# A change to a kernel

A Trainium2 kernel in Tile. Each change is traced through the code before it is run; then its result is given, and at the end why.

## The inputs

From the reference program:

~~~python
D_MODEL = 1024
BATCH = 1
SEQ = 1024
DEPTH = 2
GRID_W = 64
CTX_LEN = 256
N_MIXERS = 2
EXPAND = 2
D_INNER = EXPAND * D_MODEL
HG_HEAD_DIM = 128
HG_HEADS = D_INNER // HG_HEAD_DIM
HG_CHUNK = 32
N_HG_LAYERS = (DEPTH + 1) // 2
MLA_NOPE_DIM = 128
MLA_ROPE_DIM = 64
MLA_V_DIM = 128
MLA_HEADS = D_INNER // MLA_V_DIM
MLA_Q_RANK = D_MODEL // 4
MLA_KV_RANK = D_MODEL // 8
MLA_SCALE = (MLA_NOPE_DIM + MLA_ROPE_DIM) ** -0.5
N_MLA_LAYERS = DEPTH // 2
ROPE_THETA = 10000.0
ROPE_AXIS_DIM = MLA_ROPE_DIM // 2
Q_BLOCK = 128
NORM_EPS = 1e-6
kernel_name = "hybrid_hgrn2_mla_dit_trunk"
_drawn_inputs = setup_inputs
def setup_inputs(seed: int = 0) -> dict:
    key = jax.random.key(seed)
    ks = jax.random.split(key, 20)
    f32 = jnp.float32
    def w(k, shape, fan_in):
        return jax.random.normal(k, shape, f32) * fan_in ** -0.5
    def gain(k, shape):
        return 1.0 + 0.1 * jax.random.normal(k, shape, f32)
    mla_in = MLA_Q_RANK + MLA_KV_RANK + MLA_ROPE_DIM + D_INNER
    return {
        "x": jax.random.normal(ks[0], (BATCH, SEQ, D_MODEL), f32),
        "c": jax.random.normal(ks[1], (BATCH, D_MODEL), f32),
        "ctx": jax.random.normal(ks[2], (BATCH, CTX_LEN, D_MODEL), f32),
        "c_ctx": jax.random.normal(ks[3], (D_MODEL,), f32),
        "ada_w": w(ks[4], (DEPTH, D_MODEL, 3 * D_MODEL), D_MODEL),
        "ada_b": 0.02 * jax.random.normal(ks[5], (DEPTH, 3 * D_MODEL), f32),
        "norm_pre": gain(ks[6], (DEPTH, D_MODEL)),
        "norm_post": gain(ks[7], (DEPTH, D_MODEL)),
        "hg_w_in": w(ks[8], (N_HG_LAYERS, D_MODEL, 5 * D_INNER), D_MODEL),
        "hg_lb_logits": jax.random.normal(ks[9], (N_HG_LAYERS, 2, D_INNER), f32),
        "hg_o_norm": gain(ks[10], (N_HG_LAYERS, HG_HEAD_DIM)),
        "hg_w_out": w(ks[11], (N_HG_LAYERS, D_INNER, D_MODEL), D_INNER),
        "mla_w_in": w(ks[12], (N_MLA_LAYERS, D_MODEL, mla_in), D_MODEL),
        "mla_qa_norm": gain(ks[13], (N_MLA_LAYERS, MLA_Q_RANK)),
        "mla_w_qb": w(ks[14], (N_MLA_LAYERS, MLA_Q_RANK, MLA_HEADS * (MLA_NOPE_DIM + MLA_ROPE_DIM)), MLA_Q_RANK),
        "mla_kva_norm": gain(ks[15], (N_MLA_LAYERS, MLA_KV_RANK)),
        "mla_w_kvb": w(ks[16], (N_MLA_LAYERS, MLA_KV_RANK, MLA_HEADS * (MLA_NOPE_DIM + MLA_V_DIM)), MLA_KV_RANK),
        "mla_w_out": w(ks[17], (N_MLA_LAYERS, D_INNER, D_MODEL), D_INNER),
    }
def setup_inputs(seed=0):
    import zlib
    import numpy as np
    out = dict(_drawn_inputs(seed))
    spreads = {}
    factors = {'mla_qa_norm': 4.019}
    for name, (base, spread) in spreads.items():
        noise = np.random.default_rng([zlib.crc32(name.encode()), seed]).standard_normal(out[name].shape)
        drawn = base * np.exp(spread * noise) if base else spread * noise
        out[name] = __import__('jax').numpy.asarray(drawn.astype(out[name].dtype))
    for name, factor in factors.items():
        out[name] = (out[name] * factor).astype(out[name].dtype)
    return out
~~~

## The kernel

This version passes the check below. Parts that the changes do not touch are left out, as marked.

~~~python
from contextlib import ExitStack
from itertools import chain
import numpy as np
import concourse.bass as bass
import concourse.tile as tile
from concourse import mybir
F32 = mybir.dt.float32
F32R = mybir.dt.float32r
U8 = mybir.dt.uint8
AF = mybir.ActivationFunctionType
ALU = mybir.AluOpType
AX = mybir.AxisListType
PSUM = bass.MemoryType.PSUM
DRAM = bass.MemoryType.DRAM
P = 128
EPS = 1e-6
ROPE = 64
KVR = 128
QR = 256
def v32(ap):
    return ap.bitcast(F32)
def sub(base, off, dims):
    return bass.AP(
        tensor=base.tensor,
        offset=base.offset + off,
        ap=[list(base.ap[0])] + [list(d) for d in dims],
    )
class Net:
    def __init__(self, ctx, tc, a, dims):
        self.ctx, self.tc, self.nc, self.a = ctx, tc, tc.nc, a
        self.D, self.NH, self.NC, self.NL = dims
        self.KT = self.D // P
        self.NT = self.NC + self.NL
        self.DI = self.NH * P
        self.groups = [
            (g, min(4, self.NT - g)) for g in range(0, self.NT, 4)
        ]
        self.uid = 0
        self.qgs = [(b, min(4, self.NL - b)) for b in range(0, self.NL, 4)]
    def t(self, pool, shape, dt, tag, **kw):
        self.uid += 1
        return pool.tile(shape, dt, tag=tag, name=f"{tag}_{self.uid}", **kw)
# ... lines 43 to 58 left out
    def col(self, name):
        off, shape = VEC[name]
        n = int(np.prod(shape))
        v = self.vec[:, off : off + n]
        return v
    def rsq(self, pool, ss, n, width):
        nc = self.nc
        m = self.t(pool, [P, width], F32, "rsq_m")
        nc.gpsimd.tensor_scalar(m, ss, 1.0 / n, EPS, ALU.mult, ALU.add)
        nc.gpsimd.tensor_tensor(m, m, self.nhalf[:, :width], ALU.pow)
        return m
# ... lines 70 to 85 left out
    def silu_rows(self, pool, pp):
        nc, t, D, KT = self.nc, self.t, self.D, self.KT
        rows = []
        for s in range(2):
            r = t(pool, [P, D], F32, f"silu{s}")
            for h in range(0, KT, 4):
                n = min(4, KT - h)
                ps = t(pp, [P, 512], F32, "go"[s])
                nc.scalar.copy(r[:, h * P : (h + n) * P], self.spread(ps, self.csil[:, h : h + n, s]))
            rows.append(r)
        return rows
    def load_mask(self):
        nc = self.nc
        raw = self.t(self.wpool, [P, 5, P], F32, "raw")
        nc.sync.dma_start(raw, self.a["mask"])
        nc.vector.tensor_copy(self.mask, raw)
    def ada_tile(self, pool, wtag, rows, layer, n, streams):
        nc, t = self.nc, self.t
        w = t(pool, [P, self.D], F32, wtag)
        nc.sync.dma_start(w, self.a["ada_wT"][layer, n * P : (n + 1) * P, :])
        for i, s in enumerate(streams):
            dst = w if i == len(streams) - 1 else t(self.wpool, [P, self.D], F32, "raw")
            nc.vector.scalar_tensor_tensor(
                dst, w, 1.0, rows[s], ALU.mult, ALU.mult,
                accum_out=self.mod[:, layer, s, n : n + 1],
            )
    def ada_fix(self, layer, part, s):
        nc, KT = self.nc, self.KT
        v = lambda name: self.col(name).rearrange("p (l n) -> p l n", l=2)[:, layer]
        m = self.mod[:, layer, s, part * KT : (part + 1) * KT]
        nc.vector.tensor_add(m, m, v("ada_b")[:, part * KT : (part + 1) * KT])
        if part == 1:
            nc.vector.scalar_tensor_tensor(
                self.gain[:, layer, s], m, 1.0, v("norm_pre"), ALU.add, ALU.mult
            )
        if part == 2:
            nc.vector.tensor_mul(m, m, v("norm_post"))
    def ada_load(self, pool, k):
        for part in range(2):
            w = self.t(pool, [P, self.KT, P], F32, "adap" if (part, k) in ADA_PE else "ada")
            if (part, k) in ADA_PE:
                src = self.a["ada_nat"][part, k]
            else:
                n = part * self.KT + k
                src = self.a["ada_wT"][0, n * P : (n + 1) * P, :].rearrange("p (k c) -> p k c", c=P)
            self.nc.sync.dma_start(w, src)
            self.adas[part, k] = w
# ... lines 133 to 155 left out
    def silu_cols(self, pool):
        nc, t, KT = self.nc, self.t, self.KT
        cv = self.col("cvec").rearrange("p (s k) -> p k s", s=2)
        sg = t(pool, [P, KT, 2], F32, "csig")
        self.csil = t(pool, [P, KT, 2], F32, "csil")
        nc.scalar.activation(sg, cv, AF.Sigmoid)
        nc.vector.tensor_mul(self.csil, cv, sg)
        self.adas = {}
        self.bias1 = t(pool, [P, 2 * KT], F32, "bias1")
        nc.gpsimd.tensor_copy(self.bias1[:, :KT], self.col("ada_b")[:, :KT])
        nc.gpsimd.tensor_scalar(self.bias1[:, KT:], self.col("ada_b")[:, KT : 2 * KT], 1.0, None, ALU.add)
    def spread(self, ps, cols):
        n = cols.shape[1]
        for j in range(n):
            c = cols[:, j : j + 1].broadcast_to([P, P])
            self.nc.tensor.matmul(ps[:, j * P : (j + 1) * P], c, self.ident, start=True, stop=True)
        return ps[:, : n * P]
    def gate_row(self, pp, ptag, out, layer, s):
        KT = self.KT
        for h in range(0, KT, 4):
            n = min(4, KT - h)
            ps = self.t(pp, [P, 512], F32, ptag)
            row = self.spread(ps, self.mod[:, layer, s, 2 * KT + h : 2 * KT + h + n])
            self.nc.scalar.copy(out[:, h * P : (h + n) * P], row)
            yield
    def stream(self, tok):
        return 0 if tok < self.NC else 1
    def split(self, hi, lo, src, scale=None, eng=None):
        nc = self.nc
        if scale is not None:
            nc.scalar.activation(hi, src, AF.Copy, scale=scale)
            nc.vector.scalar_tensor_tensor(lo, src, scale, v32(hi), ALU.mult, ALU.subtract)
            return
        nc.scalar.copy(hi, src)
        (eng or nc.vector).tensor_tensor(lo, src, v32(hi), ALU.subtract)
# ... lines 191 to 227 left out
    def hidden(self, pool, pp, ptag, layer, g, xs, hh, hl, tag="h32", jtag="sqj", act=False, jpool=None):
        self.hidden_stats(pool, g, xs, jtag, act, jpool)
        for k in range(self.KT):
            self.hidden_k(pool, pp, ptag, layer, g, xs, hh, hl, k, tag, act)
    def mm3(self, ps, lh, ll, rh, rl, first, last):
        mm = self.nc.tensor.matmul
        mm(ps, lh, rh, start=first, stop=False)
        mm(ps, ll, rh, start=False, stop=False)
        mm(ps, lh, rl, start=False, stop=last)
    def pair(self, pool, shape, tag):
        lo = self.t(pool, shape, F32R, tag + "l")
        hi = self.t(pool, shape, F32R, tag + "h")
        return hi, lo
    def split_part(self, hi, lo, src, k):
        n = min(self.KT - k, max(1, self.KT // 2))
        sl = slice(k, k + n)
        raw = self.t(self.early, [P, n, P], F32, "wr")
        self.nc.sync.dma_start(raw, src[:, sl])
        self.split(hi[:, sl], lo[:, sl], raw)
    def load_split(self, pool, src, shape, tag, raws=None, eng=None):
        nc = self.nc
        hi, lo = self.pair(pool, shape, tag)
        step = max(1, 1024 // int(np.prod(shape[2:])))
        for k in range(0, shape[1], step):
            sl = slice(k, min(k + step, shape[1]))
            raw = self.t(raws or self.wpool, [P, sl.stop - k] + shape[2:], F32, "raw")
            nc.sync.dma_start(raw, src[:, sl])
            self.split(hi[:, sl], lo[:, sl], raw, eng=eng)
        return hi, lo
    def gates(self, h, m, ps, G, st, pool):
# ... lines 258 to 268 left out
        else:
            d = m - 1
            T, K = st["T"], st["K"]
# ... lines 272 to 294 left out
    def products(self, pp, st, G, lhs, rhs, lev):
# ... lines 296 to 301 left out
        A = st["A"]
# ... lines 303 to 305 left out
        elif lev >= 5:
            B = 1 << lev
# ... lines 308 to 312 left out
    def put(self, A, p3, lev):
        self.nc.vector.copy_predicated(A, self.mask[:, lev].unsqueeze(1).broadcast_to(list(A.shape)), p3)
# ... lines 315 to 330 left out
    def pair_products(self, pp, st, G, hi, lo):
        ps = self.t(pp, [P, 512], F32, "lv")
        parts = [(i, x) for i in range(2) for x in (hi, lo)]
        for n, (i, x) in enumerate(parts):
            self.nc.tensor.matmul(ps[:, :G], self.parity[:, i], x[:, i], start=n == 0, stop=n == 3)
        self.put(st["A"], ps[:, :G].rearrange("p (c t) -> p c t", t=P), 0)
    def levels(self, pool, pp, st, G):
# ... lines 338 to 340 left out
        XK, YK = st["K"][:, 0], st["K"][:, 1]
        XQ, YQ = st["QX"][:], st["QY"][:]
        T = st["T"]
        for lev in range(7):
            B = 1 << lev
            L = G // B
# ... lines 347 to 352 left out
            NK = t(pool, [P, G], F32, "KX") if lev < 6 else st["K"][:, 0]
            NQ = t(pool, [P, G], F32, f"QF{G}" if lev == 6 else "QX")
# ... lines 355 to 382 left out
            T = T2
            XK, XQ = NK[:] if lev < 6 else NK, NQ[:]
        st["KF"], st["KB"], st["QF"], st["QB"], st["T7"] = XK, YK, XQ, YQ, T
    def states(self, pool, pp, st, g, V, US):
        nc, t = self.nc, self.t
        c0, n = g
        NC, NT = self.NC, self.NT
# ... lines 390 to 414 left out
    def recur(self, sts, US):
        nc = self.nc
        NC, NT = self.NC, self.NT
# ... lines 418 to 432 left out
    def readout(self, h, pool, pp, st, g, V, Z, US, prev, yT):
# ... lines 434 to 446 left out
        for j in range(n):
            junk = t(pool, [P, P], mybir.dt.bfloat16, "ojunk")
            nc.scalar.activation(
                junk, o[:, j * P : (j + 1) * P], AF.Square, accum_out=ss[:, j : j + 1]
            )
        r = self.rsq(pool, ss[:, :n], P, n)
        on = t(pool, [P, 512], F32, "ev")
# ... lines 454 to 462 left out
    def load_qfb(self, wpool, h):
        return [
            self.load_split(wpool, self.a["w_qfbz"][h, :, m], [P, self.KT, P], "w")
            for m in range(3)
        ]
    def feed(self, pss, wq, g, hh, hl, k):
        sl = slice(g[0] * P, (g[0] + g[1]) * P)
        for ps, (wh, wl) in zip(pss, wq):
            self.mm3(ps, wh[:, k], wl[:, k], hh[:, k, sl], hl[:, k, sl], k == 0, k == self.KT - 1)
# ... lines 472 to 490 left out
    def hgrn(self, pool, wpool, pp, hh, hl, yT, wq0, ps0, side, late):
        nc, t, KT, a = self.nc, self.t, self.KT, self.a
        for h in range(self.NH):
            wq = wq0 if h == 0 else self.load_qfb(wpool, h)
            sts = []
            for c0, n in self.groups:
                G = n * P
# ... lines 498 to 515 left out
            V = V2[:, :, h % 2]
            wz = self.load_split(wpool, a["w_qfbz"][h, :, 3], [P, KT, P], "w")
            Z = t(pool, [P, self.NT * P], F32, "Z")
# ... lines 519 to 525 left out
            US = t(pool, [P, 2, self.NT, P], F32, "US")
# ... lines 527 to 532 left out
    def op_load(self, ypool, w, yT, k, tiles, keep=None, raws=None):
        nc, t, D = self.nc, self.t, self.D
        if keep is None:
            W = self.load_split(self.wpool, w[k], [P, 2, D // 2], "w", raws)
        elif k in keep:
            W = keep[k]
        else:
            own = len(keep) > W_BUFS["wl"]
            W = keep[k] = self.load_split(
# ... lines 542 to 550 left out
    def op_mm(self, acc, ld, j, k, first=None, last=None, only=(0, 1)):
        wh, wl, hi, lo = ld
        N = min(self.D, 512)
        first, last = k == 0 if first is None else first, k == self.NH - 1 if last is None else last
        sl = slice(j * P, (j + 1) * P)
        for b, ps in enumerate(acc):
            if b in only:
                bl = slice(b * N, (b + 1) * N)
                self.mm3(ps[:, :N], hi[:, sl], lo[:, sl], wh[:, bl], wl[:, bl], first, last)
    def op_run(self, groups, load, accs, done):
        NH = self.NH
        live = {}
# ... lines 563 to 580 left out
    def post_rms(self, pool, pss):
        nc, t = self.nc, self.t
        nb = len(pss)
        N = min(self.D, 512)
# ... lines 585 to 594 left out
    def post_out(self, pool, pss, x, gate, out):
        nc, t = self.nc, self.t
        N = min(self.D, 512)
        bls = [slice(b * N, (b + 1) * N) for b in range(len(pss))]
        r = self.post_rms(pool, pss)
        ys = []
        for ps, bl in zip(pss, bls):
            ys.append(t(pool, [P, 512], F32, "py"))
            nc.vector.tensor_tensor(ys[-1][:, :N], ps[:, :N], gate[:, bl], ALU.mult)
        for y, bl in zip(ys, bls):
            nc.vector.scalar_tensor_tensor(x[:, bl], y[:, :N], r[:, 0:1], x[:, bl], ALU.mult, ALU.add)
            nc.sync.dma_start(out[:, bl], x[:, bl])
    def post(self, pool, pss, x, gate, eng):
        nc, t = self.nc, self.t
        N = min(self.D, 512)
        r = self.post_rms(pool, pss)
        for b, ps in enumerate(pss):
            bl = slice(b * N, (b + 1) * N)
            y = t(pool, [P, 512], F32, "py")
            nc.vector.scalar_tensor_tensor(y[:, :N], ps[:, :N], r[:, 0:1], gate[:, bl], ALU.mult, ALU.mult)
            eng.tensor_tensor(x[:, bl], x[:, bl], y[:, :N], ALU.add)
# ... lines 616 to 676 left out
    def mla_rope(self, pool, zpool, pp, kp, a, st, qrD):
        nc, t, NL, NH = self.nc, self.t, self.NL, self.NH
        W = NH * ROPE
        N = min(512, W)
# ... lines 681 to 726 left out
    def attn_prep(self, pool, pp, a, st, qrD, zT, h, box):
        nc, t, NL = self.nc, self.t, self.NL
        LQ = NL * P
        wk = t(pool, [P, 4 * P], F32, "wk")
# ... lines 731 to 736 left out
        wv = t(pool, [P, P], F32, "wv32")
        wvh = t(pool, [P, P], F32R, "wvh")
        wvl = t(pool, [P, P], F32R, "wvl")
        nc.scalar.activation(wv, wk[:, 3 * P :], AF.Copy, scale=self.col("kva_norm"))
        self.split(wvh, wvl, wv)
        ps = t(pp, [P, 512], F32, G_TAG)
        for k in range(2):
# ... lines 744 to 773 left out
        for b, n in self.qgs:
# ... lines 775 to 779 left out
            yield
        box[h] = (qah, qal) + box["pair"][h % 2] + (wvh, wvl, z)
    def attn_scores(self, pool, pp, st, box, h, b, n, cell):
        nc, t, NT = self.nc, self.t, self.NT
        mm = nc.tensor.matmul
        N = n * P
# ... lines 786 to 789 left out
        sc = []
        m2 = t(pool, [P, 2, N], F32, "m2")
        for e in range(nb):
            m = min(2, NT - 2 * e)
# ... lines 794 to 799 left out
            sc.append((m, s))
            with self.tc.high_priority(offset=AT_PRIO):
                if e:
                    nc.vector.tensor_tensor(m2[:, :m], m2[:, :m], s[:, :m], ALU.max)
                else:
                    nc.vector.tensor_copy(m2[:, :m], s[:, :m])
            if e < nb - 1:
                yield
        mt = t(pp, [P, 2, 2 * P], F32, "mt")
        mf = m2[:, 0]
        with self.tc.high_priority(offset=AT_PRIO):
            if NT > 1:
                mf = t(pool, [P, N], F32, "mf")
                nc.vector.tensor_tensor(mf, m2[:, 0], m2[:, 1], ALU.max)
        yield
        for j in range(n):
            nc.tensor.transpose(mt[:, 0, j * P : (j + 1) * P], mf[:, j * P : (j + 1) * P], self.ident)
        mr = t(pool, [P, n], F32R, "mr")
        with self.tc.high_priority(offset=AT_PRIO):
            nc.vector.tensor_reduce(mr, mt[:, 0, :N].rearrange("p (j k) -> p j k", k=P), AX.X, ALU.max)
        yield
        for j in range(n):
            mm(
                mt[:, 1, j * P : (j + 1) * P], mr[:, j : j + 1].broadcast_to([P, P]), self.identr,
                start=True, stop=True,
            )
        with self.tc.high_priority(offset=AT_PRIO):
            nc.scalar.activation(rl[64:65, js], mt[64:65, 1, :N], AF.Copy, scale=-1.0)
        yield
        ps = []
        for e, (m, s) in enumerate(sc):
# ... lines 831 to 833 left out
            p = t(pool, [P, 2, N], F32, "p")
            with self.tc.high_priority(offset=EXP_PRIO):
                nc.scalar.activation(p[:, :m], s[:, :m], AF.Exp)
            ps.append((m, p))
# ... lines 838 to 841 left out
        if len(whole) > 1:
            l2 = t(pool, [P, 2, N], F32, "l2")
            add(l2, whole[0], whole[1], ALU.add)
            for p in whole[2:]:
                add(l2, l2, p, ALU.add)
        else:
            l2 = whole[0] if whole else None
        if l2 is not None:
            add(l, l2[:, 0], l2[:, 1], ALU.add)
        if ps[-1][0] == 1:
            last = ps[-1][1][:, 0]
            if l2 is None:
                nc.gpsimd.tensor_copy(l, last)
            else:
                add(l, l, last, ALU.add)
        cell["l"] = l
    def attn_split(self, pool, n, cell):
        if not cell or not cell["ps"]:
            return
        m, p = cell["ps"].pop(0)
        ph = self.t(pool, [P, 2, n * P], F32R, "ph")
        pl = self.t(pool, [P, 2, n * P], F32R, "pl")
        self.split(ph[:, :m], pl[:, :m], p[:, :m])
        cell["parts"].append((m, ph, pl))
    def attn_values(self, pool, pp, st, box, h, b, n, u, cell, yT):
        nc, t, NT = self.nc, self.t, self.NT
        N = n * P
        wvh, wvl, z = box[h][4:]
        acc = self.pv[:, u % 2]
        k = 0
        for m, ph, pl in cell["parts"]:
# ... lines 873 to 875 left out
            yield
        oh = t(pool, [P, N], F32R, "oh")
        ol = t(pool, [P, N], F32R, "ol")
        o32 = t(pool, [P, N], F32, "o32")
        nc.scalar.copy(o32, acc[:, :N])
        nc.scalar.copy(oh, o32)
        nc.gpsimd.tensor_tensor(ol, o32, v32(oh), ALU.subtract)
        yield
        ps = t(pp, [P, 512], F32, G_TAG)
        for j in range(n):
            nc.tensor.matmul(
                ps[:, 2 * P + j : 2 * P + j + 1], cell["l"][:, j * P : (j + 1) * P], self.ones, start=True, stop=True
            )
        self.mm3(ps[:, :N], wvh, wvl, oh, ol, True, True)
        rc = t(pool, [P, n], F32, "rc")
        nc.vector.reciprocal(rc, ps[:, 2 * P : 2 * P + n])
        row = self.lD[u : u + 1, :N]
        nc.sync.dma_start(row.rearrange("o (j p) -> p (o j)", p=P), rc)
        rb = t(pool, [P, N], F32, "rb")
        nc.sync.dma_start(rb, row.broadcast_to([P, N]))
        y = t(pool, [P, N], F32, "ya")
        nc.vector.tensor_tensor(y, ps[:, :N], z[:, b * P : b * P + N], ALU.mult)
        nc.gpsimd.tensor_tensor(y, y, rb, ALU.mult)
        nc.sync.dma_start(yT[h][:, b * P : b * P + N], y)
    def attend(self, pool, pp, a, st, qrD, zT, yT, box, tail):
        NL, NH = self.NL, self.NH
        self.pv = self.t(pp, [P, 2, 2 * P], F32, "pv")
        units = [(h, b, min(2, NL - b)) for h in range(NH) for b in range(0, NL, 2)]
        nb = -(-self.NT // 2)
        per = -(-NL // 2)
        prep = {}
        for h in range(1, NH):
            prep[h] = self.attn_prep(pool, pp, a, st, qrD, zT, h, box)
        low, old, was = None, None, None
        for u in range(len(units) + 1):
            cur, nxt, new, cell = None, None, None, None
            if u < len(units):
                h, b, n = units[u]
                cell = {}
                cur = self.attn_scores(pool, pp, st, box, h, b, n, cell)
                new = self.attn_values(pool, pp, st, box, h, b, n, u, cell, yT)
                nxt = prep.get(u // per + 1)
            for e in range(nb):
                if cur:
                    next(cur)
                elif e % 2 == 0:
                    next(tail, None)
                if was:
                    self.attn_split(pool, units[u - 1][2], was)
                if nxt and e in PREP_AT:
                    next(nxt, None)
            if nxt and u % per == per - 1:
                for _ in nxt:
                    pass
            for e in range(nb):
                if low:
                    next(low)
                if cur and e in MAX_AT:
                    next(cur)
            if low:
                next(low)
            if old:
                next(old, None)
            if cur:
                next(cur, None)
            old, low, was = low, new, cell
        next(tail, None)
        next(old, None)
        for _ in tail:
            pass
VEC = {}
def vec_layout(D, NH):
    KT = D // P
# ... lines 949 to 963 left out
def body(tc, a, out, dims):
    D, NH, NC, NL = dims
    NT = NC + NL
    with ExitStack() as ctx:
        net = Net(ctx, tc, a, dims)
        nc, t = net.nc, net.t
        cpool = ctx.enter_context(tc.tile_pool(name="cpool", bufs=1, reuse_waits="tile"))
        dpool = ctx.enter_context(tc.tile_pool(name="dpool", bufs=1, space=DRAM))
# ... lines 972 to 978 left out
        def load_x(x, tk):
            src = a["ctx"][tk * P : (tk + 1) * P] if tk < NC else a["x"][(tk - NC) * P : (tk - NC + 1) * P]
            nc.sync.dma_start(x, src)
        TP = lambda st_, name, bufs, **kw: st_.enter_context(
            tc.tile_pool(name=name, bufs=bufs, reuse_waits="tile", **kw)
        )
        wpool = Bufs(TP(ctx, "wpool", 1), W_BUFS)
        net.wpool = wpool
        hctx = ExitStack()
        hpool = TP(hctx, "hpool", 1)
        hshape = [P, net.KT, NT * P]
        hh, hl = t(hpool, hshape, F32R, "hh"), t(hpool, hshape, F32R, "hl")
        rctx = ExitStack()
        rpool = TP(rctx, "rpool", 1, side="right")
        gctx, p2 = ExitStack(), ExitStack()
        ga = TP(gctx, "hga", 2, space=PSUM)
        pp = Split(ga, {"g", "lv"}, TP(p2, "hgb", 2, space=PSUM))
        with ExitStack() as c1:
            pool = Bufs(TP(c1, "start", 1), START_BUFS)
            net.early = pool
            net.silu_cols(pool)
            g0, g1, rest = net.groups[0], net.groups[1:2], net.groups[2:]
            AH = min(5, net.KT)
            net.ada_load(pool, 0)
            rows = net.silu_rows(rpool, pp)
            xs = [t(pool, [P, D], F32, "x") for _ in range(g0[1])]
            for j, x in enumerate(xs):
                load_x(x, j)
            net.ada_load(pool, 1)
            net.bounds(pool)
            net.hidden_stats(pool, g0, xs)
            wq0 = [net.pair(wpool, [P, net.KT, P], "w") for m in range(3)]
            def part(i):
                for m, (hi, lo) in enumerate(wq0):
                    net.split_part(hi, lo, a["w_qfbz"][0, :, m], i)
            part(0)
            for k in range(2, AH):
                net.ada_load(pool, k)
            if net.KT > 1:
                part(net.KT // 2)
            ps0 = [[t(pp, [P, 512], F32, tag)[:, : g0[1] * P] for tag in ("g", "g", "o")]]
            xb = []
            for k in range(net.KT):
                if k + AH < net.KT:
                    net.ada_load(pool, k + AH)
                elif k + AH == net.KT:
                    for g in g1:
                        for j in range(g[1]):
                            xb.append(t(pool, [P, D], F32, ("ada", "adap")[j % 2]))
                            load_x(xb[-1], g[0] + j)
                for part in (1, 0):
                    net.ada_first(pool, pp, "lv", rows, part, k)
                net.hidden_k(pool, pp, "tp", 0, g0, xs, hh, hl, k, act=True)
                net.feed(ps0[0], wq0, g0, hh, hl, k)
                if k == max(0, net.KT - 3):
                    for g in g1:
                        net.hidden_stats(pool, g, xb)
            net.load_mask()
            for g in g1:
                ps0.append([t(pp, [P, 512], F32, tag)[:, : g[1] * P] for tag in B_TAGS])
                for k in range(net.KT):
                    net.hidden_k(pool, pp, "tp", 0, g, xb, hh, hl, k)
                    net.feed(ps0[1], wq0, g, hh, hl, k)
        todo = [(0, 2 * net.KT + k, (0, 1)) for k in range(net.KT)]
        todo += [(1, k, (0, 1)) for k in range(2 * net.KT)]
        todo += [(1, 2 * net.KT + k, (1,)) for k in range(net.KT)]
        yctx = ExitStack()
        with ExitStack() as c2:
            pool = Bufs(TP(c2, "hg", 1), HG_BUFS)
            share = -(-len(todo) // max(1, NH - 2))
            gates, rowgen = [], iter(())
            def side(h):
                nonlocal rowgen
                for layer, n, streams in todo[max(0, h - 1) * share : h * share]:
                    net.ada_tile(wpool, "raw", rows, layer, n, streams)
                if gates:
                    next(rowgen, None)
                elif h * share >= len(todo):
                    for layer, part, s in ((0, 2, 0), (0, 2, 1), (1, 0, 0), (1, 0, 1), (1, 1, 0), (1, 1, 1), (1, 2, 1)):
                        net.ada_fix(layer, part, s)
                    rctx.close()
                    gpool = TP(yctx, "gate", 1, side="right")
                    for s in range(2):
                        gates.append(t(gpool, [P, D], F32, f"gate{s}"))
                    rowgen = chain(*(net.gate_row(pp, "tp", gates[s], 0, s) for s in range(2)))
            def late():
                for g in rest:
                    x2 = t(pool, [P, g[1], D], F32, "US")
                    xs = [x2[:, j] for j in range(g[1])]
                    for j, x in enumerate(xs):
                        load_x(x, g[0] + j)
                    net.hidden(pool, pp, "tp", 0, g, xs, hh, hl, "ev", "raw", False, wpool)
            net.hgrn(pool, wpool, pp, hh, hl, yT0, wq0, ps0, side, late)
            for _ in rowgen:
                pass
            opg = [[0, 1]] + [list(range(i, min(i + 3, NT))) for i in range(2, NT, 3)]
            carve = Carve([t(hpool, hshape, F32R, tag) for tag in ("hh", "hl")])
            acc0 = [[t(ga, [P, 512], F32, tag) for _ in range(-(-D // 512))] for tag in ("g", "lv")]
            for k in range(NH):
                ld = net.op_load(carve, a["w_o"], yT0, k, opg[0])
                for j in range(2):
                    net.op_mm(acc0[j], ld, j, k)
        p2.close()
        zctx = ExitStack()
        zpool = TP(zctx, "zpool", 2)
        with ExitStack() as c3:
            pyp = Bufs(TP(c3, "py", 1), PY_BUFS)
            pool = Bufs(TP(c3, "po", 1), PO_BUFS)
            ob = TP(c3, "opb", 2, space=PSUM)
            xs = []
            hid = []
            def settle():
                for g, xs in hid:
                    net.hidden(pool, ga, "g", 1, (g[0], len(g)), xs, hh, hl, act=True)
                hid.clear()
            lead = min(PRE, NH - 3)
            def load(g, k):
                nonlocal hh, hl
                pre = g == opg[1] and k < lead
                if g == opg[1] and k == lead + 2:
                    hh, hl = t(hpool, hshape, F32R, "hh"), t(hpool, hshape, F32R, "hl")
                    settle()
                return net.op_load(carve if pre else pyp, a["w_o"], yT0, k, g, raws=None if pre else pyp)
            def done(tk, pss, g, end):
                x = t(pool, [P, D], F32, "x")
                load_x(x, tk)
                net.post(pool, pss, x, gates[net.stream(tk)], nc.gpsimd)
                if tk >= NC:
                    nc.sync.dma_start(x1[(tk - NC) * P : (tk - NC + 1) * P], x)
                xs.append(x)
                if end:
                    hid.append((g, list(xs)))
                    xs.clear()
                    if g != opg[0]:
                        settle()
            def accs(q, j):
                src, tag = ((ob, "ab"), (ob, "ac"), (ga, "lv"))[j]
                return [t(src, [P, 512], F32, tag) for _ in range(-(-D // 512))]
            for j in range(2):
                done(j, acc0[j], opg[0], j == 1)
            net.op_run(opg[1:], load, accs, done)
            zs = net.mla_z(zpool, wpool, ga, "lv", a, hh, hl, zT)
            for _ in range(Z_FIRST):
                next(zs, None)
        yctx.close()
        octx = ExitStack()
        mo = Bufs(TP(octx, "mo", 1, side="right"), {"pyr": 2, "pyl": 2, "pyh": 2})
        kctx = ExitStack()
        kpool = TP(kctx, "kpool", 1, side="right")
        st = {
            "vh": t(kpool, [P, NT, KVR], F32R, "vh"),
            "vl": t(kpool, [P, NT, KVR], F32R, "vl"),
            "kh": t(kpool, [P, NT * P], F32R, "kh"),
            "kl": t(kpool, [P, NT * P], F32R, "kl"),
            "kr": t(kpool, [P, NT * P], F32R, "kr"),
            "k5": t(kpool, [P, NT * P], F32R, "k5"),
            "qh": t(kpool, [P, 2, NL * P], F32R, "qh"),
            "ql": t(kpool, [P, 2, NL * P], F32R, "ql"),
        }
        nc.vector.memset(v32(st["k5"][64:]), 0.0)
        nc.vector.memset(v32(st["k5"][64:65]), 1.0)
        net.identr = t(kpool, [P, P], F32R, "identr")
        nc.vector.tensor_copy(net.identr, net.ident)
        net.ones = t(kpool, [P, 1], F32, "ones")
        nc.vector.memset(net.ones, 1.0)
        with ExitStack() as c4:
            pool = wp = Bufs(TP(c4, "mi", 1), MI_BUFS)
            pp = Split(ga, {"g"}, TP(c4, "mip", 2, space=PSUM))
            net.rope = t(wp, [P, NL, 3, ROPE // 2], F32, "rope")
            nc.sync.dma_start(net.rope, a["rope"])
            net.mla_in(pool, pp, wp, a, hh, hl, st)
            for _ in range(Z_MID):
                next(zs, None)
            for _ in net.mla_rope(pool, zpool, pp, wp, a, st, qrD):
                next(zs, None)
        actx = ExitStack()
        early = Bufs(TP(actx, "ae", 1, side="right"), AT_BUFS)
        ep = Bufs(TP(actx, "aep", 1, space=PSUM, side="right"), AT_PSUM)
        box = {}
        units = NH * -(-NL // 4) - Z_MID - Z_FIRST - NL * max(1, NH * ROPE // 512)
        for _ in range(max(0, units - Z_LAST)):
            next(zs, None)
        for _ in net.attn_prep(early, ep, a, st, qrD, zT, 0, box):
            pass
        for _ in zs:
            pass
        gctx.close()
        zctx.close()
        hctx.close()
        sctx = ExitStack()
        sp = TP(sctx, "atp", 4, space=PSUM)
        nb = -(-D // 512)
        accs = lambda pool, tag, m: [[t(pool, [P, 512], F32, tag) for _ in range(nb)] for _ in range(m)]
        mg = [[0, 1], [2, 3], [4, 5]] + [[j] for j in range(6, NL)]
        head = []
        def lead():
            head.extend(accs(sp, "s", 2))
            for k in range(K_LEAD if NH > K_LEAD else NH // 2):
                ld = net.op_load(mo, a["w_mo"], yT1, k, mg[0])
                for j in range(2):
                    net.op_mm(head[j], ld, j, k, k == 0, False)
                yield
        with ExitStack() as c5:
            pool = Split(early, EARLY, Bufs(TP(c5, "at", 1), AT_BUFS))
            pp = Split(ep, EARLY, sp)
            with tc.manual_schedule(engines=AT_ORDER):
                net.attend(pool, pp, a, st, qrD, zT, yT1, box, lead())
        actx.close()
        kctx.close()
        with ExitStack() as c6:
            kw = TP(c6, "kw", 1)
            raws = TP(c6, "raws", RAW_MO)
            ys = Bufs(TP(c6, "ys", 1), YS_BUFS)
            pool = Bufs(TP(c6, "po2", 1), PO_BUFS)
            ob = TP(c6, "ob2", 4, space=PSUM)
            gate = t(pool, [P, D], F32, "gate")
            for _ in net.gate_row(ob, "acc", gate, 1, 1):
                pass
            keep = {"pool": kw}
            def done(g, acc):
                for tk, pss in zip(g, acc):
                    x = t(raws, [P, D], F32, "raw")
                    nc.sync.dma_start(x, x1[tk * P : (tk + 1) * P])
                    net.post_out(pool, pss, x, gate, out[tk * P : (tk + 1) * P])
            k0 = K_LEAD if NH > K_LEAD else NH // 2
            ks = list(range(k0, NH)) + list(range(k0))
            for i, g in enumerate(mg):
                acc = accs(*((sp, "s") if i % 2 == 0 else (ob, "acc")), len(g)) if i else head
                run = ks if i else ks[: NH - k0]
                lds = []
                for k in run:
                    outer = len(keep) <= W_BUFS["wl"]
                    ld = net.op_load(ys if i else mo, a["w_mo"], yT1, k, g, keep, None if outer else raws)
                    if i == len(mg) - 1 and k in run[-3:]:
                        lds.append((ld, k))
                        continue
                    for j in range(len(g)):
                        net.op_mm(acc[j], ld, j, k, i > 0 and k == run[0], k == run[-1])
                with tc.manual_schedule(engines=AT_ORDER):
                    for b in range(len(acc[0])):
                        for ld, k in lds:
                            for j in range(len(g)):
                                net.op_mm(acc[j], ld, j, k, False, k == run[-1], (b,))
                done(g, acc)
        octx.close()
        sctx.close()
ADA_PE = {(0, 0), (1, 0), (1, 1), (1, 2), (1, 4), (1, 5), (1, 7)}
START_BUFS = {"wr": 3, "ada": 6, "adap": 4, "adaj": 1, "x": 4, "sqj": 1, "h32": 2, "rsq_m": 2, "ss": 2}
PY_BUFS = {"raw": 4, "pyl": 4, "pyh": 4, "pyr": 3}
PO_BUFS = {"x": 5, "h32": 2, "py": 2, "pjunk": 1, "sqj": 1, "rsq_m": 2, "ss": 2, "pss": 2}
PRE = 3
B_TAGS = ("o", "lv")
K_LEAD = 8
TWIN = lambda nc: nc.gpsimd.tensor_copy
RAW_MO = 4
YS_BUFS = {"pyr": 6, "pyl": 4, "pyh": 4}
W_BUFS = {"wl": 4, "wh": 4, "raw": 2}
MI_BUFS = {"wal": 3, "wah": 3, "t2": 1, "t3": 1, "kn": 2, "rsq_m": 2, "mss": 2, "ku": 1, "kw": 1}
AT_BUFS = {
    "qr": 1, "wk": 2, "qrh0": 2, "qrl0": 2, "qrh1": 2, "qrl1": 2, "p": 8, "ph": 7, "pl": 7,
    "m2": 2, "mf": 2, "mr": 2, "l2": 2, "l": 2, "rc": 2, "rb": 2, "wvh": 2, "wvl": 2, "ya": 2, "oh": 2, "ol": 2,
}
Z_FIRST = 3
Z_MID = 4
Z_LAST = 5
EARLY = {"wk", "qr", "za0", "wv32", "wvh", "wvl", "wqh", "wql", "qrh0", "qrl0", "pt", "pv", "mt", "s5"}
AT_PSUM = {"pt": 1, "pv": 1, "mt": 1, "s5": 1}
G_TAG = "pt"
PREP_AT = (1, 3)
MAX_AT = (2, 4)
AT_PRIO = 60
EXP_PRIO = 0
SCALE = float((128 + ROPE) ** -0.5)
AT_ORDER = {mybir.EngineType.PE}
HG_BUFS = {
    "q": 2, "K": 2, "KX": 2, "QX": 3, "QF512": 2, "QY512": 2, "A4": 2, "ev": 2,
    "rsq_m": 2, "oss": 2, "T7": 6, "ss": 1, "V": 1,
}
class Split:
    def __init__(self, first, tags, second):
        self.first, self.tags, self.second = first, tags, second
    def tile(self, shape, dt, tag, name, **kw):
        return (self.first if tag in self.tags else self.second).tile(shape, dt, tag=tag, name=name, **kw)
class Carve:
    def __init__(self, tiles):
        self.free = [x.rearrange("p a b -> p (a b)") for x in tiles]
    def tile(self, shape, dt, tag, name, **kw):
        n = int(np.prod(shape[1:]))
        i = 0 if self.free[0].shape[1] >= n else 1
        x, self.free[i] = self.free[i][:, :n], self.free[i][:, n:]
        return v32(x) if dt == F32 else x
class Bufs:
    def __init__(self, pool, bufs):
        self.pool, self.bufs = pool, bufs
    def tile(self, shape, dt, tag, name, **kw):
        return self.pool.tile(shape, dt, tag=tag, name=name, bufs=self.bufs.get(tag, 1), **kw)
def layouts(x, c, ctx, c_ctx, ada_w, ada_b, norm_pre, norm_post, hg_w_in, hg_lb_logits,
            hg_o_norm, hg_w_out, mla_w_in, mla_qa_norm, mla_w_qb, mla_kva_norm, mla_w_kvb,
            mla_w_out, grid_w=64, theta=10000.0):
    D = x.shape[-1]
    NL, NC = x.shape[1] // P, ctx.shape[1] // P
    KT = D // P
    DI = hg_w_out.shape[1]
    NH = DI // P
    f = np.float32
    cc = np.ascontiguousarray
    vec_layout(D, NH)
    cols = lambda v: np.asarray(v).reshape(-1, P).T
    vec = np.concatenate(
        [cols(v) for v in (ada_b, norm_pre, norm_post, hg_lb_logits[0], hg_o_norm, mla_qa_norm, mla_kva_norm, c_ctx, c)],
        axis=1,
    )
    W5 = hg_w_in[0].reshape(KT, P, 5, NH, P)
    w_qfbz = W5[:, :, [0, 2, 3, 4]].transpose(3, 1, 2, 0, 4)
    w_v = np.zeros((KT, P, -(-NH // 2) * 2, P), f)
    w_v[:, :, :NH] = W5[:, :, 1]
    w_v = w_v.reshape(KT, P, -1, 2 * P).transpose(2, 1, 0, 3)
    wi = mla_w_in[0].reshape(KT, P, -1)
    order = [slice(QR, QR + KVR), slice(QR + KVR, QR + KVR + ROPE), slice(0, QR)]
    w_a = np.concatenate([wi[:, :, o] for o in order], axis=-1).transpose(1, 0, 2)
    w_z = wi[:, :, QR + KVR + ROPE :].reshape(KT, P, NH, P).transpose(2, 1, 0, 3)
    qb = mla_w_qb[0].reshape(2, P, NH, P + ROPE)
    w_rope = qb[..., P:].transpose(1, 0, 2, 3).reshape(P, 2, NH * ROPE)
    w_qn = qb[..., :P].reshape(QR, NH, P).transpose(1, 2, 0)
    kvb = mla_w_kvb[0].reshape(KVR, NH, 2 * P)
    w_abs = np.concatenate(
        [w_qn, kvb[..., :P].transpose(1, 2, 0), kvb[..., P:].transpose(1, 0, 2)], axis=-1
    )
    s = np.arange(P)
    mask = np.zeros((P, 5, P), f)
    mask[:, 0] = s[:, None] // 2 == s[None] // 2
    for l in range(1, 5):
        B = 1 << l
        mask[:, l] = (s[:, None] // (2 * B) == s[None] // (2 * B)) & (s[:, None] // B != s[None] // B)
    n = np.arange(NL * P)
    half = ROPE // 4
    inv = f(theta) ** (-np.arange(0, ROPE // 2, 2, dtype=f) / f(ROPE // 2))
    row, col = (n // grid_w).astype(f), (n % grid_w).astype(f)
    ang = np.concatenate([row[:, None] * inv, col[:, None] * inv], axis=-1).astype(f)
    cos, sin = np.cos(ang).astype(f), np.sin(ang).astype(f)
    rope = np.stack([cos, -sin, sin], 1).reshape(NL, P, 3, ROPE // 2).transpose(1, 0, 2, 3)
    ins = dict(
        x=x[0], c=np.asarray(c).reshape(-1), ctx=ctx[0], c_ctx=c_ctx, ada_wT=ada_w.transpose(0, 2, 1),
        ada_nat=ada_w[0][:, : 2 * D].reshape(KT, P, 2, KT, P).transpose(2, 3, 1, 0, 4), vec=vec,
        ident=np.eye(P, dtype=f), mask=mask, rope=rope, w_qfbz=w_qfbz, w_v=w_v,
        w_o=hg_w_out[0].reshape(NH, P, 2, D // 2), w_a=w_a, w_z=w_z, w_rope=w_rope, w_abs=w_abs,
        w_mo=mla_w_out[0].reshape(NH, P, 2, D // 2),
    )
    return {k: cc(v) for k, v in ins.items()}, (D, NH, NC, NL)
def kernel(**inputs):
    import concourse.bacc as bacc
    from concourse.bass_utils import run_bass_kernel_spmd
    ins, dims = layouts(**{k: np.asarray(v) for k, v in inputs.items()})
    nc = bacc.Bacc("TRN2", target_bir_lowering=False, num_devices=1, dynamic_dma_scratch_size=1024)
    a = {
        k: nc.dram_tensor(f"in_{k}", v.shape, mybir.dt.from_np(v.dtype), kind="ExternalInput").ap()
        for k, v in ins.items()
    }
    D, NH, NC, NL = dims
    out = nc.dram_tensor("out", (NL * P, D), F32, kind="ExternalOutput").ap()
    with tile.TileContext(nc, schedule_with_timeline_sim=True) as tc:
        body(tc, a, out, dims)
    r = run_bass_kernel_spmd(nc, [{f"in_{k}": v for k, v in ins.items()}], core_ids=[0])
    return r.results[0]["out"].reshape(1, NL * P, D)
~~~

## The check

Each version is built for the chip and then run in the instruction-level simulator with its race detector on. The run must end, and the outputs must be finite and agree with the reference within bounds. A version can fail by a data race, a semaphore race, a deadlock, NaN or inf, wrong values, a read of memory that it has not written, or a refusal by the build. The simulator fills memory that was never written with NaN and refuses most reads of bytes that still belong to an earlier tile. Tile gives a tile its slot at its first write; tiles of one tag take their slots in the order in which the code first writes them, while other ready work may be reordered; a deadlock over slots is found when the kernel is built. The race detector takes semaphore waits and drains, with what follows from them, as order. Queue order serves between TensorE's matmuls and transposes, except in the row-tile case below; on another engine it does not order a compute instruction's write after an earlier compute instruction's read, whatever the distance. It also counts as data races, when nothing orders them, two engines on one PSUM bank and 32-partition quadrant, reads included; two matmuls from different row tiles of one tiling mode into one bank and quadrant; and two Pool instructions in which different Q7 cores both read or both write the same 16 partitions, the cores being counted from each operand's start partition. A wait on an engine's compute instruction covers its earlier compute instructions. Most reads of SBUF or PSUM bytes last written under another tensor's name are refused, padding included.

## Change 1, to the kernel above

~~~diff
--- before.py
+++ after.py
@@ -1181,7 +1181,7 @@
         with ExitStack() as c5:
             pool = Split(early, EARLY, Bufs(TP(c5, "at", 1), AT_BUFS))
             pp = Split(ep, EARLY, sp)
-            with tc.manual_schedule(engines=AT_ORDER):
+            with tc.manual_schedule(engines=AT_HAND):
                 net.attend(pool, pp, a, st, qrD, zT, yT1, box, lead())
         actx.close()
         kctx.close()
@@ -1236,7 +1236,7 @@
 MI_BUFS = {"wal": 3, "wah": 3, "t2": 1, "t3": 1, "kn": 2, "rsq_m": 2, "mss": 2, "ku": 1, "kw": 1}
 AT_BUFS = {
     "qr": 1, "wk": 2, "qrh0": 2, "qrl0": 2, "qrh1": 2, "qrl1": 2, "p": 8, "ph": 7, "pl": 7,
-    "m2": 2, "mf": 2, "mr": 2, "l2": 2, "l": 2, "rc": 2, "rb": 2, "wvh": 2, "wvl": 2, "ya": 2, "oh": 2, "ol": 2,
+    "m2": 2, "mf": 2, "mr": 2, "l2": 2, "l": 2, "rc": 2, "rb": 2, "wvh": 3, "wvl": 3, "ya": 2, "oh": 2, "ol": 2,
 }
 Z_FIRST = 3
 Z_MID = 4
@@ -1250,6 +1250,7 @@
 EXP_PRIO = 0
 SCALE = float((128 + ROPE) ** -0.5)
 AT_ORDER = {mybir.EngineType.PE}
+AT_HAND = {mybir.EngineType.PE, mybir.EngineType.DVE, mybir.EngineType.Activation}
 HG_BUFS = {
     "q": 2, "K": 2, "KX": 2, "QX": 3, "QF512": 2, "QY512": 2, "A4": 2, "ev": 2,
     "rsq_m": 2, "oss": 2, "T7": 6, "ss": 1, "V": 1,
~~~

### Trace

1. Hunks in order.
 - `attend` is now issued under `tc.manual_schedule(engines=AT_HAND)` instead of `AT_ORDER`.
 - `AT_BUFS` gives `wvh` and `wvl` three slots instead of two. Both tags are in `EARLY`, so the slots lie in pool `ae`. A tile is [P,128] of 4 bytes.
 - `AT_HAND` is a new set: PE, DVE, Activation. Code order now binds ACT and DVE in `attend`; Pool and the DMA issuers stay free. The later `op_mm` block keeps `AT_ORDER`.

2. Loop shape. NH=16, NL=8, NT=10 give 64 units with n=2, N=256, `nb`=5, `per`=4. Unit u's scores run at trip u. Its splits and value matmuls run at trip u+1 (`was`, `low`), and its final chunk at trip u+2 (`old`). Trip 64 has no `cur`, and the last `old` is advanced after the loop. Since ACT and DVE can no longer move a consumer ahead, the question per tag is whether every reader of the tile being evicted stands earlier in the code than the new writer.

3. `wvh`/`wvl`. Head h's last unit is 4h+3, and its `self.mm3(ps[:, :N], wvh, wvl, oh, ol, True, True)` stands at trip 4h+5. Prep of head h+2 starts at trip 4h+4, e=1, where `self.split(wvh, wvl, wv)` writes through ACT and DVE. With two slots this write would wait for a PE read one trip later, which needs ACT work queued behind the write: a cycle. With three slots, head h+2 evicts head h-1, last read at trip 4h+1. Heads 0, 1, 2 take fresh slots; head 3, written at trip 8, evicts head 0, read at trip 5; head 15, written at trip 56, evicts head 12, read at trip 53. The bump closes it.

4. `p`, 8 slots, five per unit. Exps of unit u stand at the end of trip u, and `attn_split` pops all five in the first half of trip u+1. The next exps come at the end of trip u+1. Trip 64 still pops unit 63's five. `ph`/`pl`, 7 slots: written in the first half of trip u+1, used by the value matmuls in its second half, rewritten at trip u+2. No inversion.

5. `l`, 2 slots. `cell["l"]` of unit u is read in the `old` chunk of trip u+2. Unit u+2's `l` is written in `next(cur, None)`, after `next(old, None)`. Were those swapped it would invert; as printed the read comes first. `oh`/`ol`: at trip u+2, unit u+1 writes before unit u is read, so two are live, and unit u+2 writes only at trip u+3. Two slots suffice.

6. `m2`, `mf`, `mr`, `l2`, `rc`, `ya` and single-slot `o32` are each consumed within their own trip. `o32` makes ACT wait for Pool's `ol` subtraction, whose inputs come only from earlier ACT copies.

7. PSUM. `s` has four slots, `s5` one; the exps reading them stand before the next trip's scores. `mt` is read by the DVE reduction and by ACT's `rl[64:65, js]` before the next transpose. `pv` is copied out at the same trip. The lead's four `s` tiles are first written at trip 64, after unit 63's exps. In the final chunk, `pt` is read by `reciprocal` and the multiplication by `z` before any yield.

8. `za0` is single. Is head h+2's write ahead of head h's DVE read at trip 4h+5? It may be, but its lines are left out. If it is a DMA from `zT`, its issuer is not hand-ordered and the first consumer is at trip 4h+10, so it could wait without holding ACT or DVE.

9. Left out: much of `attn_prep` and the middle of `attn_scores`, including `pt` evacuation in prep and the tags behind `qah`/`qal`. Nothing is claimed of them.

10. Races. Only order and the two slot counts change; semaphores are still generated from tile accesses. The Trainium skill (VectorE: DVE Perf Modes) warns that a same-engine read-after-write needs a semaphore, and those edges come from the same tracking, which does not depend on who picks the order. Values use the same operands, and no new operand appears.

11. Space. Growth is 2 × 512 = 1024 bytes per partition in `ae`. `ae` overlaps `hpool` (81920 bytes) at first and pool `at` later. The total cannot be formed, because the constants and prep shapes are hidden; some risk remains.

12. Weighing. A slot deadlock is the natural failure of ordering ACT and DVE by hand, and the one visible inversion, `wvh`/`wvl` at trip 4h+4, is closed by the third slot. Hidden prep tags and space are the residual risks, deadlock first. The riskiest access is the ACT write of `wvh`, closed by `"wvh": 3, "wvl": 3`. The forecast is a pass.

Verdict before the run: it passes the check (chance of passing: 73 in 100).

### Result

The version passed the check.

## Why change 1 passed

A near version deadlocked:

~~~text
DeadlockException: Deadlock detected!
Tile za0_4190_22503 (needed by I-22504, InstDMACopy from kernel.py::733) is waiting for a slot of tag 'za0' of pool 'ae' (bufs=1); all of that tag's slots are held by za0_4024_21651.
Tile qr_4486_23881 (needed by I-23882, InstDMACopy from kernel.py::736) is waiting for a slot of tag 'qr' of pool 'ae' (bufs=1); all of that tag's slots are held by qr_4191_22505.
Tile raw_6393_32786 (needed by I-32787, InstDMACopy from kernel.py::254) is waiting for a slot of tag 'raw' of pool 'wpool' (bufs=2); all of that tag's slots are held by raw_6373_32722, raw_6383_32754.
[cut]
~~~

From that version to this one:

~~~diff
--- before.py
+++ after.py
@@ -1237,5 +1237,5 @@
 AT_BUFS = {
     "qr": 1, "wk": 2, "qrh0": 2, "qrl0": 2, "qrh1": 2, "qrl1": 2, "p": 8, "ph": 7, "pl": 7,
-    "m2": 2, "mf": 2, "mr": 2, "l2": 2, "l": 2, "rc": 2, "rb": 2, "wvh": 2, "wvl": 2, "ya": 2, "oh": 2, "ol": 2,
+    "m2": 2, "mf": 2, "mr": 2, "l2": 2, "l": 2, "rc": 2, "rb": 2, "wvh": 3, "wvl": 3, "ya": 2, "oh": 2, "ol": 2,
 }
 Z_FIRST = 3
~~~

The new order set holds ACT and DVE to code order, so a slot must not be needed before its last reader can run. The tightest place is `self.split(wvh, wvl, wv)`. Head h+2's prep reaches it at trip 4h+4, e=1. Head h's last reader, `self.mm3(ps[:, :N], wvh, wvl, oh, ol, True, True)` of unit 4h+3, comes at trip 4h+5. That matmul needs `nc.scalar.copy(oh, o32)`, which ACT has later in trip 4h+4.

With two slots, ACT's write of `wvh` waits for PE, and PE waits for an ACT copy queued behind that write. With `"wvh": 3, "wvl": 3`, head h+2 takes head h-1's slot, last read at trip 4h+1.

The near version differs only in those two counts, and it deadlocked. Its printed message names `za0`, `qr` and `raw`, not `wvh`; the rest is cut. These are likely consequences: `za0` is freed only after the `z` multiplication that follows the stuck matmul, and it stays single-slot in the passing version. The deciding rule comes from the task's slot rule and the code's order; the message confirms a build-time slot deadlock.

On a chip. No chip run of this version is shown, and a pass in the simulator leaves that open.

The trace in hindsight. Step 3 decided it, and its numbers recount: head 3 is written at trip 8 against a read at trip 5, and head 15 at trip 56 against head 12's read at trip 53. Step 8's doubt is settled: the message shows an `InstDMACopy` needing `za0` in the near version, and the single slot passes here. Step 11's space doubt and step 9's hidden prep tags are settled for this build by the pass. Steps 8, 9 and 11 rested partly on left-out lines. Step 3 took the split to run at e=1, with nearby prep lines hidden, and the near version's failure agrees.

To carry over. When more engines are put under a hand-written order, compare for each rotating tag the trip where a new tile is written with the trip where the evicted tile is last read. Check too whether that read needs work queued behind the write.
